# A change to a kernel

A Trainium2 kernel in raw Bass. Each change is traced through the code before it is run; then its result is given, and at the end why.

## The inputs

From the reference program:

~~~python
D_MODEL = 1024
BATCH = 1
SEQ = 1024
DEPTH = 1
HEAD_DIM = 64
N_HEADS_SB = 4
N_HEADS_DIL = 4
N_HEADS_FOX = 4
W_SB = N_HEADS_SB * HEAD_DIM
W_DIL = N_HEADS_DIL * HEAD_DIM
W_FOX = N_HEADS_FOX * HEAD_DIM
CONV_WIDTH = D_MODEL - W_SB - W_DIL - W_FOX
N_CONV_GROUPS = 4
CONV_K = 3
DIL_PATTERNS = ((128, 1), (512, 4), (2048, 16))
BLOCK_Q = 128
REL_BUCKETS = 32
REL_MAX_DIST = 2048
D_FF = ((8 * D_MODEL + 3 * 256 - 1) // (3 * 256)) * 256
PROJ_WIDTH = 3 * W_SB + 3 * W_DIL + 3 * W_FOX + 3 * CONV_WIDTH + N_HEADS_FOX
DN_ALPHA = (2 * DEPTH) ** 0.25
DN_BETA = (8 * DEPTH) ** -0.25
LN_EPS = 1e-5
kernel_name = "hybrid_parallel_sb_dilated_fox_shortconv"
_drawn_inputs = setup_inputs
def setup_inputs(seed: int = 0) -> dict:
    key = jax.random.key(seed)
    ks = jax.random.split(key, 13)
    f32 = jnp.float32
    nrm = lambda k, shape, s: jax.random.normal(k, shape, f32) * s
    return {
        "x": jax.random.normal(ks[0], (BATCH, SEQ, D_MODEL), f32),
        "w_in": nrm(ks[1], (DEPTH, D_MODEL, PROJ_WIDTH), D_MODEL ** -0.5),
        "f_bias": 1.0 + nrm(ks[2], (DEPTH, N_HEADS_FOX), 0.1),
        "conv_w": nrm(ks[3], (DEPTH, CONV_K, CONV_WIDTH), CONV_K ** -0.5),
        "w_out": nrm(ks[4], (DEPTH, D_MODEL, D_MODEL), D_MODEL ** -0.5 * DN_BETA),
        "rel_bias": nrm(ks[5], (REL_BUCKETS, N_HEADS_DIL), 0.1),
        "ln1_g": 1.0 + nrm(ks[6], (DEPTH, D_MODEL), 0.02),
        "ln1_b": nrm(ks[7], (DEPTH, D_MODEL), 0.02),
        "w_gate": nrm(ks[8], (DEPTH, D_MODEL, D_FF), D_MODEL ** -0.5),
        "w_up": nrm(ks[9], (DEPTH, D_MODEL, D_FF), D_MODEL ** -0.5),
        "w_down": nrm(ks[10], (DEPTH, D_FF, D_MODEL), D_FF ** -0.5 * DN_BETA),
        "ln2_g": 1.0 + nrm(ks[11], (DEPTH, D_MODEL), 0.02),
        "ln2_b": nrm(ks[12], (DEPTH, D_MODEL), 0.02),
    }
def setup_inputs(seed=0):
    import zlib
    import numpy as np
    out = dict(_drawn_inputs(seed))
    spreads = {}
    factors = {'f_bias': 53.888, 'rel_bias': 8.0, 'ln1_b': 2.751, 'ln2_g': 8.015, 'ln2_b': 8.174}
    for name, (base, spread) in spreads.items():
        noise = np.random.default_rng([zlib.crc32(name.encode()), seed]).standard_normal(out[name].shape)
        drawn = base * np.exp(spread * noise) if base else spread * noise
        out[name] = __import__('jax').numpy.asarray(drawn.astype(out[name].dtype))
    for name, factor in factors.items():
        out[name] = (out[name] * factor).astype(out[name].dtype)
    return out
~~~

## The kernel

This version passes the check below. Parts that the changes do not touch are left out, as marked.

~~~python
from contextlib import ExitStack
import concourse.bass as bass
import numpy as np
from concourse import mybir
F32 = mybir.dt.float32
F32R = mybir.dt.float32r
BF16 = mybir.dt.bfloat16
ACT = mybir.ActivationFunctionType
ALU = mybir.AluOpType
P = 128
S = 1024
D = 1024
KC = D // P
ST = S // P
HALF = 512
HD = 64
SCALE = HD ** -0.5
FF = 2816
FC = FF // P
GROUPS = FC // 2
PAIRED = (GROUPS - 3) // 2
GATES = 4
W_KIND = 3 * 256
CONV0 = 3 * W_KIND
GATE0 = CONV0 + 3 * 256
ALPHA = 2.0 ** 0.25
EPS = 1e-5
MASKED = 1e30
BUCKETS, MAX_DIST = 32, 2048
SB, DIL, FOX = 0, 1, 2
VW = 192
TAB = 1279
TOEP = 1152
def bucket_starts():
    d = np.arange(S)
    exact = BUCKETS // 2
    nf = np.maximum(d, 1).astype(np.float32)
    large = exact + (np.log(nf / np.float32(exact)) / np.float32(np.log(MAX_DIST / exact))
                     * np.float32(BUCKETS - exact)).astype(np.int32)
    b = np.where(d < exact, d, np.minimum(large, BUCKETS - 1))
    return [(int(k), int(np.argmax(b == k))) for k in range(BUCKETS) if (b == k).any()]
def layer(nc, x, w_in, f_bias, conv_w, w_out, rel_bias, ln1_g, ln1_b, w_gate, w_up, w_down,
# ... lines 43 to 45 left out
    qk_scr = nc.dram_tensor("qk_scr", [6, 2, P, 2, S], F32, kind="Internal").ap()
    v_scr = nc.dram_tensor("v_scr", [6, P, 2, ST, VW], F32, kind="Internal").ap()
    tab_scr = nc.dram_tensor("tab_scr", [4, TAB], F32, kind="Internal").ap()
    cum_scr = nc.dram_tensor("cum_scr", [4, S], F32, kind="Internal").ap()
    X_Q = 2 * ST
    KIND_Q = 12
    PROJ_UNITS = 6 * 3
    CONV_ORDER = [("b", 0), ("c", 0), ("b", 1), ("h", 0), ("c", 1), ("h", 1), ("f", 0)]
    CONV_COL = {"b": CONV0, "c": CONV0 + 256, "h": CONV0 + 512}
    STEPS = [(pr, h, g) for pr in range(6) for h in range(2) for g in (0, 2, 1, 3)]
    NS = len(STEPS)
    CUM = [0]
    for _, _, g in STEPS:
        CUM.append(CUM[-1] + g + 1)
    QUANTA = [(s, j) for s in range(NS) for j in range(STEPS[s][2] + 1)]
    TILES = [(s, a) for s in range(2, NS) for a in range(2)]
    def on_dve(s, a):
        return kind(s) == SB and STEPS[s][2] >= 2 and a == 1
    def finished(s, a, dve):
        return sum(on_dve(r, b) == dve for r in range(s + 1) for b in range(2) if (r, b) <= (s, a))
    def start(s, a):
        return CUM[s - 2] + min(a, STEPS[s - 2][2])
    def kind(s):
        return STEPS[s][0] // 2
    def width(s):
        return (2 * STEPS[s][2] + 2) * P
    persistent, early, attn, late = ExitStack(), ExitStack(), ExitStack(), ExitStack()
    with persistent:
        def sb(stack, name, shape, dt=F32):
            return stack.enter_context(nc.sbuf_tensor(name, shape, dt))
        def sem(name):
            return persistent.enter_context(nc.semaphore(name))
# ... lines 78 to 84 left out
        def stacks(stack, par):
            for lst, nm in ((q_st, "q_st"), (kh_st, "kh_st"), (kl_st, "kl_st")):
                lst.append([sb(stack, f"{nm}{par}{h}", [P, S], F32R) for h in range(2)])
            v_t.append(sb(stack, f"v_t{par}", [P, 2, ST, VW], F32R))
# ... lines 89 to 122 left out
        h_lo = sb(late, "h_lo", [P, 2, 2, S], F32R)
# ... lines 124 to 130 left out
        psA = persistent.enter_context(nc.psum_tensor("psA", [P, 4, HALF], F32))
        psB = persistent.enter_context(nc.psum_tensor("psB", [P, 4, HALF], F32))
# ... lines 133 to 161 left out
        gu_done, silu_done, h_done = sem("gu_done"), sem("silu_done"), sem("h_done")
        hhi_done, hlo_done = sem("hhi_done"), sem("hlo_done")
        dn_done, psb_drained = sem("dn_done"), sem("psb_drained")
        stored = sem("stored")
        dve_step = sem("dve_step")
        def in_unit(col):
            return w_in[:, col].rearrange("(k p) n -> p k n", p=P)
        def as_chunks(slot):
            return slot.rearrange("p (k n) -> p k n", k=KC)
        block = persistent.enter_context(nc.Block())
        @block.sync
        def _(sp):
# ... lines 174 to 180 left out
            QK_COL = [0, 256, 128, 384]
            def load_qk(col, slot):
                sp.dma_start(as_chunks(raw[:, slot, :]), in_unit(col)).then_inc(raw_loaded[slot], 16)
            def load_v(kind_i, half, slot):
                rows = w_in[half * HALF:(half + 1) * HALF, bass.ds(kind_i * W_KIND + 512, 256)]
                sp.dma_start(raw[:, slot, :].rearrange("p (k n) -> p k n", k=4),
                             rows.rearrange("(k p) n -> p k n", p=P)).then_inc(raw_loaded[slot], 16)
# ... lines 188 to 242 left out
            def load_pair(pr):
                par = pr % 2
                for h in range(2):
                    for which, part, stride, dst in ((0, 0, S, q_st), (1, 0, 0, kh_st), (1, 1, 0, kl_st)):
                        at = ((pr * 2 + which) * P + h * HD) * 2 * S + part * S
                        sp.dma_start(dst[par][h][:, :].bitcast(F32),
                                     bass.AP(qk_scr.tensor, at, [[stride, 2], [2 * S, HD], [1, S]]))\
                          .then_inc(qkv_loaded[par], 16)
                sp.dma_start(v_t[par][:, :, :, :].bitcast(F32), v_scr[pr]).then_inc(qkv_loaded[par], 16)
            def load_bias(hd):
                if hd < 8:
                    src = bass.AP(tab_scr.tensor, (hd - 4) * TAB, [[1, P], [1, TOEP]])
                    dst = bias_t[:, hd % 2, :]
                else:
                    src = bass.AP(cum_scr.tensor, (hd - 8) * S, [[0, P], [1, S]])
                    dst = bias_t[:, hd % 2, 0:S]
                sp.dma_start(dst, src).then_inc(bias_loaded[hd % 2], 16)
# ... lines 260 to 275 left out
            def slot_free(u):
                if isinstance(u, int) and u < 3:
                    return
                sp.wait_ge(w3hi_ready, u - 2)
                sp.wait_ge(w3lo_ready, u - 2)
# ... lines 281 to 295 left out
            def load_gu(u, slot, w, chunk):
                slot_free(u)
                sp.dma_start(as_chunks(raw3[:, slot, :]),
                             w[:, bass.ds(chunk * P, P)].rearrange("(k p) n -> p k n", p=P))\
                  .then_inc(raw3_loaded[slot], 16)
            def load_dn(u, slot, chunk):
                slot_free(u)
                sp.dma_start(raw3[:, slot, :], w_down[bass.ds(chunk * P, P), :])\
                  .then_inc(raw3_loaded[slot], 16)
# ... lines 305 to 307 left out
            def load_group(it, j):
                at = 12 + 6 * j
                load_gu(12 * it + at, at % 3, w_gate, 4 * it + (2 * j + 2))
                load_gu(12 * it + (at + 1), (at + 1) % 3, w_up, 4 * it + (2 * j + 2))
                load_dn(12 * it + (at + 2), (at + 2) % 3, 4 * it + 2 * j)
                load_dn(12 * it + (at + 3), (at + 3) % 3, 4 * it + (2 * j + 1))
                load_gu(12 * it + (at + 4), (at + 4) % 3, w_gate, 4 * it + (2 * j + 3))
                load_gu(12 * it + (at + 5), (at + 5) % 3, w_up, 4 * it + (2 * j + 3))
# ... lines 316 to 356 left out
            def split_lo(u, slot, n_loaded):
                pool.wait_ge(raw_loaded[slot], n_loaded)
                pool.wait_ge(whi_ready, u + 1)
                pool.tensor_tensor(w_lo[:, slot, :], raw[:, slot, :], w_hi[:, slot, :].bitcast(F32),
                                   ALU.subtract).then_inc(wlo_ready, 1)
# ... lines 362 to 371 left out
            def probabilities(s, a):
                t, W = 2 * s + a, width(s)
                p = probs[s % 3][:, a, 0:W]
                if kind(s) == SB:
                    pool.wait_ge(rest_scanned, t + 1)
                    pool.tensor_tensor(p[:, 0:W - 1], p[:, 0:W - 1], rest[s % 2][:, a, 1:W], ALU.mult)\
                        .then_inc(probs_ready, 1)
                else:
                    pool.wait_ge(rden_ready, t - 32 + 1)
                    pool.tensor_tensor(p, p, rden[:, t % 8:t % 8 + 1].broadcast_to([P, W]), ALU.mult)\
                        .then_inc(probs_ready, 1)
            def split3_lo(u, slot, n_loaded):
                pool.wait_ge(raw3_loaded[slot % 3], n_loaded)
                pool.wait_ge(w3hi_ready, u + 1)
                pool.tensor_tensor(w3_lo[:, slot, :], raw3[:, slot % 3, :], w3_hi[:, slot, :].bitcast(F32),
                                   ALU.subtract).then_inc(w3lo_ready, 1)
            for s in range(NS):
                for a in range(2):
                    if not on_dve(s, a):
                        probabilities(s, a)
            for u in range(12):
                split3_lo(u, u % 6, 16 * (u // 3 + 1))
            with pool.Fori(0, PAIRED) as it:
                for c in range(12):
                    split3_lo(12 * it + (12 + c), c % 6, 64 * it + 16 * (4 + c // 3 + 1))
            for u in range(12 + 12 * PAIRED, 8 + 3 * FC):
                split3_lo(u, u % 6, 16 * (u // 3 + 1))
        @block.scalar
        def _(act):
            def split_hi(slot, n_loaded):
                act.wait_ge(raw_loaded[slot], n_loaded)
                act.activation(w_hi[:, slot, :], raw[:, slot, :], ACT.Copy).then_inc(whi_ready, 1)
            for Q in range(X_Q):
                st, h = divmod(Q, 2)
                if Q == 8:
                    split_hi(0, 16)
                act.wait_ge(q_done, Q + 1)
                act.activation(act_hi[:, 4 * h:4 * h + 4, st * P:(st + 1) * P],
                               psA[:, Q % 4, :].rearrange("p (k n) -> p k n", k=4), ACT.Copy)\
                   .then_inc(q_hi, 1)
            for c in (1, 2):
                split_hi(c, 16)
            act.wait_ge(gap_zeroed, 1)
            with act.Fori(0, 3) as i:
                for c in range(6):
                    if c < 4:
                        for n in range(2):
                            Q = 2 * c + n
                            act.wait_ge(q_done, 12 * i + (X_Q + Q + 1))
                            if Q >= 4:
                                act.wait_ge(stored_qk[Q % 4], 32 * i + 16)
                            act.activation(stg[:, Q % 4, 0, :], psA[:, Q % 4, :], ACT.Copy,
                                           scale=-SCALE if c % 2 == 0 else 1.0).then_inc(q_hi, 1)
                    elif c == 5:
                        for v in range(4):
                            act.wait_ge(q_done, 12 * i + (X_Q + 8 + v + 1))
                            if v >= 2:
                                act.wait_ge(stored_v[v % 2], 64 * i + 32)
                            for pr in range(2):
                                op = act.activation(
                                    stg_v[:, v % 2, 0, pr, :, :]
                                    .rearrange("p s (w n) -> p s w n", n=HD)[:, :, 0:3:2, :],
                                    psA[:, v, :].rearrange("p (s r w n) -> p s r w n", s=2, r=2, w=2)
                                    [:, :, pr, :, :], ACT.Copy)
                            op.then_inc(q_hi, 1)
                    for d in {4: (), 5: (4, 5)}.get(c, (c,)):
                        split_hi(d % 3, 32 * i + 16 * ((d + 3) // 3 + 1))
                for k in range(4):
                    act.wait_ge(stored_qk[k], 32 * i + 32)
                for k in range(2):
                    act.wait_ge(stored_v[k], 64 * i + 64)
            act.wait_ge(tab_ready, 1)
            for c, (what, ch) in enumerate(CONV_ORDER):
                for n in range(2):
                    if what == "h":
                        continue
                    act.wait_ge(conv_done, 2 * c + n + 1)
                    cols, bank = slice(n * HALF, (n + 1) * HALF), psB[:, (2 * c + n) % 4, :]
                    if what == "f":
                        act.activation(gate_f[:, cols], bank[0:GATES], ACT.Identity,
                                       bias=fb_t[:, 0:1]).then_inc(gate_step, 1)
                        continue
                    if (what, ch, n) == ("c", 1, 0):
                        act.wait_ge(conv_dve, 2)
                    act.activation(conv_b[:, ch, cols] if what == "b" else conv_c[:, cols], bank,
                                   ACT.Copy).then_inc(conv_act, 1)
                if c + 3 < len(CONV_ORDER):
                    u = PROJ_UNITS + c + 3
                    act.wait_ge(conv_done, 2 * c + 2)
                    split_hi(u % 3, 16 * (u // 3 + 1) + 16 * (c + 3 == 6))
            act.wait_ge(gate_step, 2)
            def softmax_part(s, a):
                t, W = 2 * s + a, width(s)
                p = probs[s % 3][:, a, 0:W]
                if kind(s) == SB:
                    z = psA[:, 2 * a:2 * a + 2, :].rearrange("p b n -> p (b n)")[:, 0:W]
                    if s >= 3:
                        act.wait_ge(pt_ready, CUM[s - 2])
                    elif s == 2:
                        act.wait_ge(conv_split, 2)
                    act.wait_ge(z_ready, t + 1)
                    act.activation(p, z, ACT.Sigmoid, scale=-1.0)
                    if s >= 2:
                        if on_dve(s - 2, a):
                            act.wait_ge(probs_ready_dve, finished(s - 2, a, True))
                        else:
                            act.wait_ge(probs_ready, finished(s - 2, a, False))
                    act.activation(rest[s % 2][:, a, 0:W], z, ACT.Sigmoid).then_inc(z_read_act, 1)
                else:
                    act.wait_ge(z_read_dve, t - 32 + 1)
                    act.activation(p, p, ACT.Exp, bias=negmax[:, t % 8:t % 8 + 1], scale=-1.0,
                                   accum_out=den[:, t % 8:t % 8 + 1]).then_inc(exp_done, 1)
            def transposed_hi(s, j):
                k = CUM[s] + j
                act.wait_ge(pt_ready, k + 1)
                if k >= 3:
                    act.wait_ge(pv_done, k - 2)
                act.activation(pt_hi[:, k % 3, :, :].rearrange("p b n -> p (b n)"), psB[:, k % 2, :],
                               ACT.Copy).then_inc(pt_hi_done, 1)
            def mixed_hi(s):
                pr, h, g = STEPS[s]
                act.wait_ge(pv_done, CUM[s + 1])
                lanes = slice(h * HD, (h + 1) * HD)
                act.activation(act_hi[lanes, pr, g * 256:(g + 1) * 256], psB[lanes, 2 + s % 2, 0:256],
                               ACT.Copy).then_inc(o_hi, 1)
            def split3_hi(slot, n_loaded):
                act.wait_ge(raw3_loaded[slot % 3], n_loaded)
                act.activation(w3_hi[:, slot, :], raw3[:, slot % 3, :], ACT.Copy).then_inc(w3hi_ready, 1)
            for s in range(2):
                for a in range(2):
                    softmax_part(s, a)
                if s == 0:
                    for ch in range(2):
                        act.wait_ge(conv_ready, 2 * ch + 2)
                        act.activation(act_hi[:, 6 + ch, :], conv_out[:, ch, :], ACT.Copy)\
                           .then_inc(q_hi, 1)
            act.activation(gate_e[:, :], gate_f[:, :], ACT.Abs).then_inc(gate_step, 1)
            act.wait_ge(gate_step, 3)
            act.activation(gate_e[:, :], gate_e[:, :], ACT.Exp, scale=-1.0).then_inc(gate_step, 1)
            act.wait_ge(gate_step, 4)
            act.activation(gate_e[:, :], gate_e[:, :], ACT.Ln, bias=1.0).then_inc(gate_step, 1)
            for k, (s, j) in enumerate(QUANTA):
                transposed_hi(s, j)
                for r, a in TILES:
                    if start(r, a) + (0 if kind(r) == SB else 1) == k:
                        softmax_part(r, a)
                for r in range(NS):
                    if CUM[r + 1] + 1 == k:
                        mixed_hi(r)
                if CUM[NS - 2] <= k < CUM[NS - 2] + 3:
                    split3_hi(k - CUM[NS - 2], 16)
            mixed_hi(NS - 1)
            def split3(u):
                if u >= 6:
                    act.wait_ge(wo_done, ST if u < 10 else 2 * ST)
                split3_hi(u % 6, 16 * (u // 3 + 1))
            def ln_root(n, st):
                act.wait_ge(ln_stats, n + 1)
                act.activation(std[:, st % 2, 0:1], mv[:, st % 2, 1:2], ACT.Sqrt, bias=eps_t[:, 0:1])\
                   .then_inc(ln_std, 1)
            def x1_hi_part(st):
                for h in range(2):
                    q = 2 * st + h
                    act.wait_ge(x1_t, q + 1)
                    act.activation(act_hi[:, 4 * h:4 * h + 4, st * P:(st + 1) * P],
                                   psB[:, q % 4, :].rearrange("p (k n) -> p k n", k=4), ACT.Copy)\
                       .then_inc(x1_hi, 1)
                act.activation(y[:, st, :], y[:, st, :], ACT.Copy, scale=ALPHA).then_inc(x1_scaled, 1)
            for u in range(3, 10):
                split3(u)
            for st in range(ST + 2):
                if st < ST:
                    ln_root(st, st)
                if st >= 2:
                    x1_hi_part(st - 2)
            for u in range(10, 14):
                split3(u)
            def gated_unit(n_gu, par, ch):
                for n in range(2):
                    act.wait_ge(gu_done, n_gu + n + 1)
                    act.activation(silu_t[:, n, :], psA[:, 2 * n, :], ACT.Silu).then_inc(silu_done, 1)
                for n in range(2):
                    act.wait_ge(h_done, n_gu + n + 1)
                    act.activation(h_hi[:, par, ch, n * HALF:(n + 1) * HALF], h_t[:, n, :], ACT.Copy)\
                       .then_inc(hhi_done, 1)
            gated_unit(0, 0, 0)
            gated_unit(2, 0, 1)
            def group(it, j):
                for m in range(3):
                    for c in range(2):
                        u = 12 + 6 * j + 2 * m + 2 + c
                        split3_hi(u % 6, 64 * it + 16 * (u // 3 + 1))
                    if m != 1:
                        gated_unit(8 * it + (4 + 4 * j + m), (j + 1) % 2, m // 2)
            with act.Fori(0, PAIRED) as it:
                for j in range(2):
                    group(it, j)
            group(PAIRED, 0)
            for c in range(2):
                for u in (68 + 2 * c, 69 + 2 * c):
                    split3_hi(u % 6, 16 * (u // 3 + 1))
                gated_unit(4 * (GROUPS - 1) + 2 * c, 0, c)
            for u in (72, 73):
                split3_hi(u % 6, 16 * (u // 3 + 1))
            for st in range(ST):
                ln_root(ST + st, st)
        @block.vector
        def _(dve):
            chained = [0]
            def chain(op):
                chained[0] += 1
                op.then_inc(dve_step, 1)
                dve.wait_ge(dve_step, chained[0])
            for Q in range(X_Q):
                st, h = divmod(Q, 2)
                part = (slice(None), slice(4 * h, 4 * h + 4), slice(st * P, (st + 1) * P))
                dve.wait_ge(q_hi, Q + 1)
                dve.tensor_tensor(act_lo[part], psA[:, Q % 4, :].rearrange("p (k n) -> p k n", k=4),
                                  act_hi[part].bitcast(F32), ALU.subtract).then_inc(q_lo, 1)
            tab = conv_out[0:4].rearrange("p a n -> p (a n)")[:, 0:TAB]
            base = conv_u[0:4, 2:2 + S]
            dve.wait_ge(small_loaded, 48)
            chain(dve.memset(base, 0.0))
            chain(dve.memset(tab, MASKED))
            starts = bucket_starts()
            for n, (b, d0) in enumerate(starts):
                d1 = starts[n + 1][1] if n + 1 < len(starts) else S
                seg = base[:, d0:d1]
                op = dve.scalar_tensor_tensor(out=seg, in0=seg, scalar=rel_t[:, b:b + 1], in1=seg,
                                              op0=ALU.subtract, op1=ALU.add)
            chain(op)
            for lo, hi, step, count in ((0, 128, 1, 1), (0, 128, 4, 2), (0, 128, 16, 3),
                                        (132, 512, 4, 1), (144, 512, 16, 2), (528, 1008, 16, 1)):
                chain(dve.tensor_scalar(tab[:, lo + TAB - S:hi + 1 + TAB - S:step], base[:, lo:hi + 1:step],
                                        -float(np.log(count)), None, ALU.add))
            dve.memset(base, 0.0).then_inc(tab_ready, 1)
            dve.wait_ge(gap_zeroed, 1)
            with dve.Fori(0, 3) as i:
                for c in range(4):
                    for n in range(2):
                        Q = 2 * c + n
                        dve.wait_ge(q_hi, 12 * i + (X_Q + Q + 1))
                        if c % 2 == 0:
                            op = dve.scalar_tensor_tensor(
                                out=stg[:, Q % 4, 1, :], in0=psA[:, Q % 4, :], scalar=-SCALE,
                                in1=stg[:, Q % 4, 0, :].bitcast(F32), op0=ALU.mult, op1=ALU.subtract)
                        else:
                            op = dve.tensor_tensor(stg[:, Q % 4, 1, :], psA[:, Q % 4, :],
                                                   stg[:, Q % 4, 0, :].bitcast(F32), ALU.subtract)
                        op.then_inc(q_lo, 1)
                for v in range(4):
                    dve.wait_ge(q_hi, 12 * i + (X_Q + 8 + v + 1))
                    for pr in range(2):
                        heads = [stg_v[:, v % 2, part, pr, :, :]
                                 .rearrange("p s (w n) -> p s w n", n=HD)[:, :, 0:3:2, :]
                                 for part in range(2)]
                        op = dve.tensor_tensor(
                            heads[1], psA[:, v, :].rearrange("p (s r w n) -> p s r w n", s=2, r=2, w=2)
                            [:, :, pr, :, :], heads[0].bitcast(F32), ALU.subtract)
                    op.then_inc(q_lo, 1)
            dve.wait_ge(tab_stored, 16)
            dve.wait_ge(gap_zeroed, 3)
            n_act = {("c", 0): 2, ("c", 1): 6}
            for c, (what, ch) in enumerate(CONV_ORDER):
                if what != "h":
                    continue
                for n in range(2):
                    dve.wait_ge(conv_done, 2 * c + n + 1)
                    dve.wait_ge(conv_act, n_act["c", ch] + n + 1)
                    cols = slice(n * HALF, (n + 1) * HALF)
                    dve.tensor_tensor(conv_u[:, 2 + n * HALF:2 + (n + 1) * HALF],
                                      psB[:, (2 * c + n) % 4, :], conv_c[:, cols], ALU.mult)\
                       .then_inc(conv_dve, 1)
                    dve.wait_ge(conv_dve, 2 * ch + n + 1)
                    u_at = [slice(n * HALF + tap, (n + 1) * HALF + tap) for tap in range(3)]
                    chain(dve.tensor_scalar(conv_y[:, cols], conv_u[:, u_at[2]], conv_wt[:, 2, ch:ch + 1],
                                            None, ALU.mult))
                    for tap in (1, 0):
                        chain(dve.scalar_tensor_tensor(out=conv_y[:, cols], in0=conv_u[:, u_at[tap]],
                                                       scalar=conv_wt[:, tap, ch:ch + 1],
                                                       in1=conv_y[:, cols], op0=ALU.mult, op1=ALU.add))
                    dve.tensor_tensor(conv_out[:, ch, cols], conv_y[:, cols], conv_b[:, ch, cols], ALU.mult)\
                       .then_inc(conv_ready, 1)
            def scores_min(s, a):
                if kind(s) == SB:
                    return
                pr, h, g = STEPS[s]
                t, W, i = 2 * s + a, width(s), 2 * g + a
                hd = 2 * pr + h
                z = psA[:, 2 * a:2 * a + 2, :].rearrange("p b n -> p (b n)")[:, 0:W]
                if kind(s) == DIL:
                    end = TOEP - (896 - i * P)
                    bias = bias_t[:, h, end - W:end][:, ::-1]
                else:
                    bias = bias_t[:, h, 0:W]
                dve.wait_ge(z_ready, t + 1)
                dve.wait_ge(pt_ready, CUM[s - 2])
                if g == 0 and a == 0:
                    dve.wait_ge(bias_loaded[hd % 2], 16 * ((hd - 4) // 2 + 1))
                dve.tensor_tensor_reduce(out=probs[s % 3][:, a, 0:W], in0=z,
                                         in1=bias, scale=1.0, scalar=2 * MASKED,
                                         op0=ALU.add, op1=ALU.min,
                                         accum_out=negmax[:, t % 8:t % 8 + 1]).then_inc(z_read_dve, 1)
            def shares(s, a):
                t, W = 2 * s + a, width(s)
                if kind(s) == SB:
                    r = rest[s % 2][:, a, 0:W]
                    dve.wait_ge(z_read_act, t + 1)
                    dve.tensor_tensor_scan(r[:, ::-1], r[:, ::-1], r[:, ::-1], 1.0, ALU.mult, ALU.bypass)\
                       .then_inc(rest_scanned, 1)
                    if on_dve(s, a):
                        p = probs[s % 3][:, a, 0:W - 1]
                        dve.wait_ge(rest_scanned, t + 1)
                        dve.tensor_tensor(p, p, r[:, 1:W], ALU.mult).then_inc(probs_ready_dve, 1)
                else:
                    c = slice(t % 8, t % 8 + 1)
                    dve.wait_ge(exp_done, t - 32 + 1)
                    dve.reciprocal(rden[:, c], den[:, c]).then_inc(rden_ready, 1)
            def transposed_lo(s, j):
                k = CUM[s] + j
                dve.wait_ge(pt_hi_done, k + 1)
                dve.tensor_tensor(pt_lo[:, k % 3, :, :].rearrange("p b n -> p (b n)"), psB[:, k % 2, :],
                                  pt_hi[:, k % 3, :, :].rearrange("p b n -> p (b n)").bitcast(F32),
                                  ALU.subtract).then_inc(pt_lo_done, 1)
            def mixed_lo(s):
                pr, h, g = STEPS[s]
                dve.wait_ge(o_hi, s + 1)
                lanes = slice(h * HD, (h + 1) * HD)
                dve.tensor_tensor(act_lo[lanes, pr, g * 256:(g + 1) * 256], psB[lanes, 2 + s % 2, 0:256],
                                  act_hi[lanes, pr, g * 256:(g + 1) * 256].bitcast(F32), ALU.subtract)\
                   .then_inc(o_lo, 1)
            for s in range(2):
                for a in range(2):
                    shares(s, a)
            dve.wait_ge(gate_step, 5)
            chain(dve.scalar_tensor_tensor(out=gate_f[:, :], in0=gate_f[:, :], scalar=0.0,
                                           in1=gate_e[:, :], op0=ALU.min, op1=ALU.subtract))
            dve.tensor_tensor_scan(gate_e[:, :], gate_f[:, :], gate_f[:, :], 0.0, ALU.add,
                                   ALU.bypass).then_inc(cum_ready, 1)
            for k, (s, j) in enumerate(QUANTA):
                transposed_lo(s, j)
                for r, a in TILES:
                    if start(r, a) == k:
                        scores_min(r, a)
                for r, a in TILES:
                    if start(r, a) + 1 == k:
                        shares(r, a)
                for r in range(NS):
                    if CUM[r + 1] + 1 == k:
                        mixed_lo(r)
            mixed_lo(NS - 1)
            ln_chained = [0]
            def ln_chain(op):
                ln_chained[0] += 1
                op.then_inc(ln_step, 1)
                dve.wait_ge(ln_step, ln_chained[0])
            def ln_moments(st):
                for n in range(2):
                    op = dve.bn_stats(stats[:, st % 2, n, :], y[:, st, n * HALF:(n + 1) * HALF])
                ln_chain(op)
                dve.bn_aggr(mv[:, st % 2, :], stats[:, st % 2, :, :]).then_inc(ln_stats, 1)
            def ln_finish(n, st, parts=1):
                dve.wait_ge(ln_std, n + 1)
                dve.wait_ge(ln_stats, n + 1)
                ln_chain(dve.reciprocal(std[:, st % 2, 1:2], std[:, st % 2, 0:1]))
                yt = y[:, st, :]
                ln_chain(dve.scalar_tensor_tensor(out=yt, in0=yt, scalar=mv[:, st % 2, 0:1],
                                                  in1=gb[:, 0, :], op0=ALU.subtract, op1=ALU.mult))
                for part in range(parts):
                    cols = slice(part * D // parts, (part + 1) * D // parts)
                    dve.scalar_tensor_tensor(out=yt[:, cols], in0=yt[:, cols], scalar=std[:, st % 2, 1:2],
                                             in1=gb[:, 1, cols], op0=ALU.mult, op1=ALU.add)\
                       .then_inc(ln_done, 1)
            def x1_lo_part(st):
                for h in range(2):
                    q = 2 * st + h
                    part = (slice(None), slice(4 * h, 4 * h + 4), slice(st * P, (st + 1) * P))
                    dve.wait_ge(x1_hi, q + 1)
                    dve.tensor_tensor(act_lo[part], psB[:, q % 4, :].rearrange("p (k n) -> p k n", k=4),
                                      act_hi[part].bitcast(F32), ALU.subtract).then_inc(psb_drained, 1)
            for nh in range(2):
                for st in range(ST + (2 if nh else 0)):
                    if st < ST:
                        q = nh * ST + st
                        if nh == 0:
                            dve.wait_ge(res_loaded[st], 16)
                        dve.wait_ge(wo_done, q + 1)
                        yp = y[:, st, nh * HALF:(nh + 1) * HALF]
                        dve.scalar_tensor_tensor(out=yp, in0=yp, scalar=ALPHA, in1=psA[:, q % 4, :],
                                                 op0=ALU.mult, op1=ALU.add).then_inc(y_added, 1)
                        if nh == 1:
                            dve.wait_ge(y_added, q + 1)
                            ln_moments(st)
                    if nh == 1 and 1 <= st <= ST:
# ... lines 766 to 770 left out
            def gated_unit(n_gu, par, ch):
                for n in range(2):
                    dve.wait_ge(silu_done, n_gu + n + 1)
                    if not (isinstance(n_gu, int) and n_gu == 0):
                        dve.wait_ge(hlo_done, n_gu + (n - 1))
                    dve.tensor_tensor(h_t[:, n, :], psA[:, 2 * n + 1, :], silu_t[:, n, :], ALU.mult)\
                       .then_inc(h_done, 1)
                for n in range(2):
                    cols = slice(n * HALF, (n + 1) * HALF)
                    dve.wait_ge(hhi_done, n_gu + n + 1)
                    dve.tensor_tensor(h_lo[:, par, ch, cols], h_t[:, n, :],
                                      h_hi[:, par, ch, cols].bitcast(F32), ALU.subtract).then_inc(hlo_done, 1)
            def add_down(n_dn, st, nh):
                q = 2 * st + nh
                dve.wait_ge(dn_done, n_dn + q + 1)
                yp = y[:, st, nh * HALF:(nh + 1) * HALF]
                dve.tensor_tensor(yp, yp, psB[:, q % 4, :], ALU.add).then_inc(psb_drained, 1)
# ... lines 788 to 790 left out
            def group(it, j):
                gated_unit(8 * it + (4 + 4 * j), (j + 1) % 2, 0)
                for q in range(16):
                    add_down(32 * it + 16 * j, q // 2, q % 2)
                gated_unit(8 * it + (4 + 4 * j + 2), (j + 1) % 2, 1)
# ... lines 796 to 799 left out
            for c in range(2):
                gated_unit(4 * (GROUPS - 1) + 2 * c, 0, c)
            n_dn = 16 * (GROUPS - 2)
            dve.wait_ge(ln_rows, 64)
            for st in range(ST + 1):
# ... lines 805 to 814 left out
        def _(pe):
            def product(dst, w, v, first, last):
                pe.matmul(dst, w[0], v[0], start=first, stop=False)
                pe.matmul(dst, w[0], v[1], start=False, stop=False)
                return pe.matmul(dst, w[1], v[0], start=False, stop=last)
            def act_cols(k, cols):
                return act_hi[:, k, cols], act_lo[:, k, cols]
# ... lines 822 to 833 left out
            def unit_w(slot):
                return [as_chunks(w[:, slot, :]) for w in (w_hi, w_lo)]
            def feature_major(dst, slot, n):
                w = unit_w(slot)
                for k in range(KC):
                    op = product(dst, (w[0][:, k, :], w[1][:, k, :]),
                                 act_cols(k, slice(n * HALF, (n + 1) * HALF)), k == 0, k == KC - 1)
                return op
            pe.wait_ge(q_lo, X_Q)
            with pe.Fori(0, 3) as i:
                for c in range(4):
                    pe.wait_ge(wlo_ready, 6 * i + (c + 1))
                    for n in range(2):
                        Q = 2 * c + n
                        pe.wait_ge(q_lo, 12 * i + (X_Q + Q - 3))
                        op = feature_major(psA[:, Q % 4, :], c % 3, n)
                        op.then_inc(q_done, 1)
                pe.wait_ge(wlo_ready, 6 * i + 6)
                for v in range(4):
                    pe.wait_ge(q_lo, 12 * i + (X_Q + 8 + v - 3))
                    for s2 in range(2):
                        st = 2 * v + s2
                        for k in range(KC):
                            slot = (4 + k // 4) % 3
                            w = [t[:, slot, (k % 4) * 256:(k % 4 + 1) * 256] for t in (w_hi, w_lo)]
                            op = product(psA[:, v, s2 * 256:(s2 + 1) * 256],
                                         act_cols(k, slice(st * P, (st + 1) * P)), w,
                                         k == 0, k == KC - 1)
                    op.then_inc(q_done, 1)
            bank_free = {4: (conv_act, 1), 5: (conv_act, 2), 6: (conv_act, 3), 7: (conv_act, 4),
                         8: (conv_act, 5), 9: (conv_act, 6), 10: (conv_dve, 1), 11: (conv_dve, 2),
                         12: (conv_act, 7), 13: (conv_act, 8)}
            for c in range(7):
                u = PROJ_UNITS + c
                pe.wait_ge(wlo_ready, u + 1)
                for n in range(2):
                    v = 2 * c + n
                    if v in bank_free:
                        pe.wait_ge(*bank_free[v])
                    feature_major(psB[:, v % 4, :], u % 3, n).then_inc(conv_done, 1)
            def scores(s, a):
                pr, h, g = STEPS[s]
                par, W = pr % 2, width(s)
                if h == 0 and g == 0 and a == 0:
                    pe.wait_ge(qkv_loaded[par], 16 * 7 * (pr // 2 + 1))
                if s == 0 and a == 0:
                    pe.wait_ge(consts_ready, 8)
                    pe.wait_ge(q_lo, X_Q + 3 * KIND_Q)
                t, i = 2 * s + a, 2 * g + a
                if t >= 2:
                    if t - 2 < 32:
                        pe.wait_ge(z_read_act, t - 1)
                    else:
                        pe.wait_ge(z_read_dve, t - 2 - 32 + 1)
                q = q_st[par][h][:, i * P:(i + 1) * P]
                masked = kind(s) != DIL
                for b, c0 in enumerate(range(0, W, HALF)):
                    n = min(HALF, W - c0)
                    last = c0 + n == W
                    z = psA[:, 2 * a + b, 0:n]
                    pe.matmul(z, q, kh_st[par][h][:, c0:c0 + n], start=True, stop=False)
                    op = pe.matmul(z, q, kl_st[par][h][:, c0:c0 + n], start=False,
                                   stop=not (masked and last))
                    if masked and last:
                        op = pe.matmul(psA[:, 2 * a + b, n - 256:n], ident_bf[:, :],
                                       masks[:, int(kind(s) == SB), a, :], start=False, stop=True)
                op.then_inc(z_ready, 1)
            def transposes(s, j):
                k = CUM[s] + j
                if k >= 2:
                    pe.wait_ge(pt_lo_done, k - 1)
                else:
                    pe.wait_ge(conv_dve, 4)
                    pe.wait_ge(gate_step, 2)
                for a in range(2):
                    if j == 0:
                        if on_dve(s, a):
                            pe.wait_ge(probs_ready_dve, finished(s, a, True))
                        else:
                            pe.wait_ge(probs_ready, finished(s, a, False))
                    for b in range(2):
                        kb = 2 * j + b
                        op = pe.transpose(psB[:, k % 2, b * 256 + a * P:b * 256 + (a + 1) * P],
                                          probs[s % 3][:, a, kb * P:(kb + 1) * P], ident[:, :])
                op.then_inc(pt_ready, 1)
            def values(s, j):
                pr, h, g = STEPS[s]
                k = CUM[s] + j
                if j == 0 and s >= 2:
                    pe.wait_ge(o_lo, s - 1)
                pe.wait_ge(pt_lo_done, k + 1)
                for b in range(2):
                    v = [v_t[pr % 2][:, part, 2 * j + b, h * HD:h * HD + P] for part in range(2)]
                    op = product(psB[:, 2 + s % 2, 0:256], v, (pt_hi[:, k % 3, b, :], pt_lo[:, k % 3, b, :]),
                                 j == 0 and b == 0, j == g and b == 1)
                op.then_inc(pv_done, 1)
            for s in range(2):
                for a in range(2):
                    scores(s, a)
            for k, (s, j) in enumerate(QUANTA):
                transposes(s, j)
                for r, a in TILES:
                    if start(r, a) == k:
                        scores(r, a)
                if k >= 2:
                    values(*QUANTA[k - 2])
            values(*QUANTA[-2])
            values(*QUANTA[-1])
            pe.wait_ge(conv_split, 2)
            pe.wait_ge(o_lo, NS)
            pe.wait_ge(z_read_dve, 64)
            def x1_transposes(st):
                pe.wait_ge(ln_done, st + 1)
                for h in range(2):
                    q = 2 * st + h
                    if q >= 4:
                        pe.wait_ge(psb_drained, q - 3)
                    for k in range(4):
                        c = 4 * h + k
                        op = pe.transpose(psB[:, q % 4, k * P:(k + 1) * P], y[:, st, c * P:(c + 1) * P],
                                          ident[:, :])
                    op.then_inc(x1_t, 1)
            for nh in range(2):
                for st in range(ST):
                    if st < ST:
                        q = nh * ST + st
                        if q >= 4:
                            pe.wait_ge(y_added, q - 3)
                        for k in range(KC):
                            u = 4 * nh + k // 2
                            if st == 0 and k % 2 == 0:
                                pe.wait_ge(w3lo_ready, u + 1)
                            w = [t[:, u % 6, (k % 2) * HALF:(k % 2 + 1) * HALF] for t in (w3_hi, w3_lo)]
                            op = product(psA[:, q % 4, :], act_cols(k, slice(st * P, (st + 1) * P)), w,
                                         k == 0, k == KC - 1)
                        op.then_inc(wo_done, 1)
                    if nh == 1 and st >= 2:
                        x1_transposes(st - 2)
            def gate_up(u, slot, n_gu, halves=range(2)):
                pe.wait_ge(w3lo_ready, u + 2)
                for n in halves:
                    if not (isinstance(n_gu, int) and n_gu == 0):
                        pe.wait_ge(h_done, n_gu + (n - 1))
                    for m in range(2):
                        w = [as_chunks(t[:, slot + m, :]) for t in (w3_hi, w3_lo)]
                        for k in range(KC):
                            op = product(psA[:, 2 * n + m, :], (w[0][:, k, :], w[1][:, k, :]),
                                         act_cols(k, slice(n * HALF, (n + 1) * HALF)), k == 0, k == KC - 1)
                    op.then_inc(gu_done, 1)
            def down(u, slot, n_dn, par, n_h):
                pe.wait_ge(w3lo_ready, u + 2)
                pe.wait_ge(hlo_done, n_h)
                for q in range(16):
                    st, nh = divmod(q, 2)
                    pe.wait_ge(psb_drained, n_dn + (X_Q + q - 3))
                    for ch in range(2):
                        w = [t[:, slot + ch, nh * HALF:(nh + 1) * HALF] for t in (w3_hi, w3_lo)]
                        cols = slice(st * P, (st + 1) * P)
                        op = product(psB[:, q % 4, :], (h_hi[:, par, ch, cols], h_lo[:, par, ch, cols]), w,
                                     ch == 0, ch == 1)
                    op.then_inc(dn_done, 1)
            pe.wait_ge(psb_drained, X_Q // 2)
            pe.wait_ge(y_added, 2 * ST)
            gate_up(8, 2, 0, [0])
            for st in (ST - 2, ST - 1):
                x1_transposes(st)
            pe.wait_ge(psb_drained, X_Q)
            gate_up(8, 2, 0, [1])
            gate_up(10, 4, 2)
            def group(it, j):
                at = 12 + 6 * j
                gate_up(12 * it + at, 0, 8 * it + (4 + 4 * j))
                down(12 * it + (at + 2), 2, 32 * it + 16 * j, j % 2, 8 * it + (4 + 4 * j))
                gate_up(12 * it + (at + 4), 4, 8 * it + (4 + 4 * j + 2))
            with pe.Fori(0, PAIRED) as it:
                for j in range(2):
                    group(it, j)
            group(PAIRED, 0)
            gate_up(66, 0, 4 * (GROUPS - 1))
            gate_up(68, 2, 4 * (GROUPS - 1) + 2)
            def last_down(q, ch):
                st, nh = divmod(q, 2)
                slot, par, c = (4, 5, 0, 1)[ch], 1 - ch // 2, ch % 2
                w = [t[:, slot, nh * HALF:(nh + 1) * HALF] for t in (w3_hi, w3_lo)]
                cols = slice(st * P, (st + 1) * P)
                return product(psB[:, q % 4, :], (h_hi[:, par, c, cols], h_lo[:, par, c, cols]), w,
                               ch == 0, ch == 3)
            n_dn = 16 * (GROUPS - 2)
            for q in range(16):
                pe.wait_ge(psb_drained, n_dn + (X_Q + q - 3))
                if q == 0:
                    pe.wait_ge(w3lo_ready, 73)
                    for q2 in range(2):
                        if q2:
                            pe.wait_ge(psb_drained, n_dn + (X_Q + q2 - 3))
                        for ch in range(3):
                            last_down(q2, ch)
                    pe.wait_ge(w3lo_ready, 74)
                    pe.wait_ge(hlo_done, 4 * GROUPS)
                for ch in range(3 if q < 2 else 0, 4):
                    op = last_down(q, ch)
                op.then_inc(dn_done, 1)
_NAMES = ["x", "w_in", "f_bias", "conv_w", "w_out", "rel_bias", "ln1_g", "ln1_b", "w_gate", "w_up",
          "w_down", "ln2_g", "ln2_b"]
def kernel(**inputs):
    import numpy as _np
    import concourse.bacc as _bacc
    from concourse import mybir as _mybir
    from concourse.bass_utils import run_bass_kernel_spmd as _run
    nc = _bacc.Bacc("TRN2", target_bir_lowering=False, num_devices=1)
    arrays, args = {}, []
    for name in _NAMES:
        a = _np.ascontiguousarray(inputs[name])
        arrays[f"in_{name}"] = a
        args.append(nc.dram_tensor(f"in_{name}", a.shape, _mybir.dt.from_np(a.dtype),
                                   kind="ExternalInput").ap())
    args.append(nc.dram_tensor("out_x", (1, S, D), F32, kind="ExternalOutput").ap())
    layer(nc, *args)
    r = _run(nc, [arrays], core_ids=[0])
    return r.results[0]["out_x"]
~~~

## The check

Each version is built for the chip and then run in the instruction-level simulator with its race detector on. The run must end, and the outputs must be finite and agree with the reference within bounds. A version can fail by a data race, a semaphore race, a deadlock, NaN or inf, wrong values, a read of memory that it has not written, or a refusal by the build. The simulator fills memory that was never written with NaN and refuses most reads of bytes that still belong to an earlier tile.

## Change 1, to the kernel above

~~~diff
--- before.py
+++ after.py
@@ -568,11 +568,9 @@
                     group(it, j)
             group(PAIRED, 0)
             for c in range(2):
-                for u in (68 + 2 * c, 69 + 2 * c):
+                for u in ((68, 69), (70, 71, 72, 73))[c]:
                     split3_hi(u % 6, 16 * (u // 3 + 1))
                 gated_unit(4 * (GROUPS - 1) + 2 * c, 0, c)
-            for u in (72, 73):
-                split3_hi(u % 6, 16 * (u // 3 + 1))
             for st in range(ST):
                 ln_root(ST + st, st)
         @block.vector
~~~

### Trace

1. The single hunk, in the tail of the scalar stream.
 - Line one: for c = 1 the split list becomes (70, 71, 72, 73); for c = 0 it stays (68, 69).
 - Line two: the separate loop over (72, 73) after the last `gated_unit` is removed.
 - Touched: `w3_hi` slots 4, 5, 0, 1, `raw3` slots 72 % 3 = 0 and 73 % 3 = 1, waits on `raw3_loaded`, increments of `w3hi_ready`. Net effect: 72 and 73 move ahead of `gated_unit(42, 0, 1)`.

2. Constants. FC = 22, GROUPS = 11, PAIRED = 4, so 4*(GROUPS-1) = 40. `group(PAIRED, 0)` on PE is gate_up(60, slot 0, n_gu 36), down(62, slot 2), gate_up(64, slot 4, n_gu 38). Then come gate_up(66, 0, 40), gate_up(68, 2, 42) and the last downs on slots (4, 5, 0, 1).
 Scalar, new order: split 68, 69; gated_unit(40); split 70, 71, 72, 73; gated_unit(42); `ln_root`.

3. Does split 72 overwrite `w3_hi` slot 0 while gate_up(66) still reads it? Slots 0 and 1 hold units 66 and 67. gate_up(66) runs halves n = 0, 1, each over m = 0, 1, with `op.then_inc(gu_done, 1)` on the last matmul of each half, raising `gu_done` to 41 and 42.
 `gated_unit(40, 0, 0)` waits `act.wait_ge(gu_done, n_gu + n + 1)`, that is 41 and then 42, before the moved splits. The skill page on TensorE states that matmuls complete in program order, so 42 means every read of slots 0 and 1 by gate_up(66) is over. The old place waited for 44, which also covered gate_up(68), but that one reads slots 2 and 3. Line `act.wait_ge(gu_done, ...)` at n = 1 orders the write.

4. The same question for `w3_lo` slots 0 and 1, written by GpSimd with no wait on PE of its own. `split3_lo(72)` has `pool.wait_ge(w3hi_ready, u + 1)`, i.e. 73, raised by the scalar split of 72, which itself follows gu_done ≥ 42. The chain reaches the low half too; 73 waits for 74 likewise.

5. Slots 4 and 5, units 70 and 71: the former holders 64, 65 are read by gate_up(64), which raises `gu_done` to 39 and 40. Already below 42; position unchanged.

6. Can the scalar engine now block for ever at split 72? It waits raw3_loaded[0] ≥ 16*(72//3+1) = 400; slot 0 takes units 0, 3, ..., 72, which is 25 loads, 400. Correct. Split 73 waits 400 on slot 1, its 25th load.
 By `slot_free`, load 72 needs w3hi_ready ≥ 70 and w3lo_ready ≥ 70: units up to 69, split by scalar before gated_unit(40) and by GpSimd after it. Load 73 needs 71 of both, i.e. unit 70, split just ahead on scalar. GpSimd's tail loop `for u in range(12 + 12 * PAIRED, 8 + 3 * FC)` runs 60..73 in order with no wait on `gated_unit`.
 So neither load depends, through printed lines, on gated_unit(42). The queue's own tail calls for 70..73 are left out; nothing printed shows them waiting on unit 42's products.

7. Does PE need gated_unit(42) to go on before 72 is split? gate_up(68) waits w3lo_ready ≥ 70 and h_done ≥ 41, 42. Those h_done values come from VectorE's gated_unit(40), whose silu was issued before the moved splits. gate_up(68) therefore finishes on its own. `last_down` then waits w3lo_ready ≥ 73, then 74 and hlo_done ≥ 44; scalar reaches gated_unit(42) after step 6's loads, and VectorE follows. No cycle.

8. Could early w3hi_ready or w3lo_ready let something through too soon? The highest waits are 73 and 74 in `last_down`, each reading units that the count covers: 73 covers 70, 71, 72 for ch 0..2 and 74 covers 73. Increment order is still u = 68..73, one producer per semaphore, so no count changes meaning.
 `h_hi` data for ch 3 is gated separately: the last ch of q = 0 follows hlo_done ≥ 44. The first three use par 1 (both chunks) and par 0 chunk 0. Chunk 0's low half is written by VectorE's gated_unit(40); h_done ≥ 42 alone does not prove it, but that line and its waits are untouched, and w3lo_ready 73 now comes earlier, so this must be checked.

9. Who orders `h_lo[:, 0, 0]` (gated_unit 40, hlo_done 41, 42) before `last_down(q2, 2)`, which reads par = 1 - 2//2 = 0, c = 0? Printed PE waits before it: w3lo_ready 73; `psb_drained` n_dn + X_Q - 3 = 144 + 13 = 157; the earlier h_done 42 from gate_up(68). None of them is hlo_done ≥ 42.
 Formerly w3lo_ready 73 implied scalar had passed gated_unit(42), whose h_done ≥ 43 comes after VectorE's `dve.wait_ge(hlo_done, n_gu + (n - 1))`: 41 at n = 0, and 42 at n = 1 before h_done 44. Scalar waited h_done 44 before split 72, so hlo_done ≥ 42 was implied.

10. Now split 72 follows only gated_unit(40) on scalar, which proves h_done 42 and issues hhi up to 42, not hlo_done 42. The psb_drained waits at 157 and 158 are add_downs; those for q2 = 0, 1 concern group 9's 16 downs, which VectorE's printed order may place before gated_unit(40) or after (lines 796 to 799 are left out). 
11. Those add_downs are countable. `group(PAIRED, 0)` adds n_dn 128..143, so 157 and 158 (16 from the x1 part, plus 141 and 142) lie inside its `add_down` loop. VectorE runs that loop before gated_unit(38), hence before gated_unit(40), so they prove nothing about hlo_done 42.
 Remaining routes: the GpSimd splits wait only on raw3_loaded and w3hi_ready, and `slot_free` waits only on the two split counters. The `h_hi` read is covered, being written by scalar ahead of the splits. No printed line orders the two `h_lo` subtracts of gated_unit(40) before last_down(0, 2). hlo_done ≥ 44 is waited only after that read.

12. Weighing: the slot overwrite and the deadlock close. The unordered pair is VectorE's write of `h_lo[:, 0, 0, cols]` and PE's read in the first three chunks of q2 = 0, 1. gate_up(68) probably makes the values right in time, but the ordering edge went away with the move. Step 8's concern stands, and a data race is the forecast.

Verdict before the run: it fails with a data race (chance of passing: 10 in 100).

### Result

The version failed with a data race.

~~~text
RaceCondition: Single-core race (core 0)
READ(h_lo) without proper synchronization with prior op WRITE(h_lo) which is DVE instruction #832, but this READ is only synchronized with DVE instructions through #831.
Prior Instruction I-3571 : DVE TensorTensor wait:S[hhi_done]>=41 out=[dt.float32r@h_lo_set:[[4096, 128], [1, 512]]] in=[dt.float32@h_t_set:[[1024, 128], [1, 512]], dt.float32@h_hi_set:[[4096, 128], [1, 512]]] op=AluOpType.subtract  update:S[hlo_done]++1
Current Instruction I-8587 :  PE Matmult out=[dt.float32@psB_set:[[2048, 128], [1, 512]]] in=[dt.float32r@w3_set:[[12288, 128], [1, 512]], dt.float32r@h_lo_set:[[4096, 128], [1, 128]]] start_tensor_calc=False stop_tensor_calc=False tile_size=(128, 128) tile_position=(0, 0) 
~~~

## Trying a fix

Steps 9 to 11 found this: DVE #832, waiting `hhi_done` >= 41, is `gated_unit(40)`'s first `h_lo` subtract, raising `hlo_done` to 41; PE's I-8587 matmul in `last_down(0, 2)` lacks that edge. PE must wait for `hlo_done` 42, both halves of chunk 0, before these reads.

~~~diff
--- before.py
+++ after.py
@@ -1022,4 +1022,5 @@
                 if q == 0:
                     pe.wait_ge(w3lo_ready, 73)
+                    pe.wait_ge(hlo_done, 4 * GROUPS - 2)
                     for q2 in range(2):
                         if q2:
~~~

`4 * GROUPS - 2` is 42, so both subtracts of `gated_unit(40)` precede every read by `last_down(q2, 2)`. They need only `gu_done` 42 and the scalar copies before the moved splits, so no cycle arises. Increments 43 and 44 follow 42 on VectorE, so the lower threshold is safe. The remaining risk is a second lost edge in the left-out tails; the printed `w3_hi`, `w3_lo`, `raw3` and `h_hi` accesses remain ordered. Chance of passing: 93 in 100.

The patched version passed the check.

The run confirms that the one added wait cures the fault: no race, deadlock or wrong value remains in the simulator (the patched version was not run on a chip). The moved splits stay. 41 would cover `last_down(0, 2)` and `last_down(1, 2)`, and the wait could stand just before ch 2, since ch 0 and 1 read par 1; their overlap with VectorE is given up. The forecast's "They need only" leaves out VectorE's own earlier instructions, among them `add_down` calls that wait on `dn_done`. PE raises those counts before `gu_done` 42, so "no cycle" still holds.

## Why change 1 failed

The rule, which the Trainium skill's overview states for the chip, is that engines synchronize only through semaphores.

Before the change, split 72 followed scalar's `gated_unit(42)`, which waits for h_done 44. VectorE posts that only after `dve.wait_ge(hlo_done, n_gu + (n - 1))` = 42. On a chip nothing orders the pair either, so stale `h_lo` is possible, though gate_up(68)'s matmuls leave much slack (not run).

The trace in hindsight. Steps 9 and 11 decided it and hold: step 9 found the lost implication of `hlo_done` 42, and step 11 closed the `psb_drained` route.

Step 12 is loose in "PE's read in the first three chunks": only ch 2 reads par 0, chunk 0. Since q2 = 0, 1 both give st = 0, only the n = 0 subtract overlaps, of the two that step 11 left unordered.

Step 10 left "before gated_unit(40) or after" open. Step 11 settled it, though its place for VectorE's `group(PAIRED, 0)` call is only likely, as lines 796 to 799 are left out. The patched version's pass supports step 6's finding that the moved splits do not deadlock.

To carry over. When a producer's step moves ahead of another unit in its stream, list what a consumer's counter wait implied through the old order, and check that each other buffer read behind that wait still has its own ordering.
